# A change to a kernel

A Trainium2 kernel in Tile. Each change is traced through the code before it is run; then its result is given, and at the end why.

## The inputs

From the reference program:

~~~python
D_MODEL = 1024
BATCH = 1
SEQ = 2048
DEPTH = 1
MLA_HEADS = 8
Q_LORA_RANK = 256
KV_LORA_RANK = 256
QK_NOPE_DIM = 64
QK_ROPE_DIM = 32
V_HEAD_DIM = 64
ROPE_THETA = 10000.0
Q_BLOCK = 128
SWA_HEADS = 8
SWA_KV_HEADS = 2
SWA_HEAD_DIM = 64
WINDOW = 128
BAND_BLOCK = 128
MIX_WIDTH = MLA_HEADS * V_HEAD_DIM + SWA_HEADS * SWA_HEAD_DIM
IN_SPLITS = (Q_LORA_RANK, KV_LORA_RANK, QK_ROPE_DIM,
             SWA_HEADS * SWA_HEAD_DIM, SWA_KV_HEADS * SWA_HEAD_DIM, SWA_KV_HEADS * SWA_HEAD_DIM)
IN_WIDTH = sum(IN_SPLITS)
D_FF = 2816
CONV_WIDTH = 3
LN_EPS = 1e-5
RMS_EPS = 1e-6
DEEPNORM_ALPHA = (2.0 * DEPTH) ** 0.25
DEEPNORM_BETA = (8.0 * DEPTH) ** -0.25
NEG_BIG = -1e30
kernel_name = "hybrid_mla_swa_convffn_deepnorm"
_drawn_inputs = setup_inputs
def setup_inputs(seed: int = 0) -> dict:
    key = jax.random.key(seed)
    ks = jax.random.split(key, 20)
    f32 = jnp.float32
    def nrm(k, shape, scale):
        return jax.random.normal(k, shape, f32) * scale
    x = jax.random.normal(ks[0], (BATCH, SEQ, D_MODEL), f32)
    positions = jnp.broadcast_to(jnp.arange(SEQ, dtype=jnp.int32)[None, :], (BATCH, SEQ))
    return {
        "x": x,
        "positions": positions,
        "w_in": nrm(ks[1], (D_MODEL, IN_WIDTH), D_MODEL ** -0.5),
        "q_norm_g": 1.0 + nrm(ks[2], (Q_LORA_RANK,), 0.02),
        "w_q_b": nrm(ks[3], (Q_LORA_RANK, MLA_HEADS * (QK_NOPE_DIM + QK_ROPE_DIM)), Q_LORA_RANK ** -0.5),
        "kv_norm_g": 1.0 + nrm(ks[4], (KV_LORA_RANK,), 0.02),
        "w_kv_b": nrm(ks[5], (KV_LORA_RANK, MLA_HEADS * (QK_NOPE_DIM + V_HEAD_DIM)), KV_LORA_RANK ** -0.5),
        "swa_sinks": nrm(ks[6], (SWA_HEADS,), 0.5),
        "w_o": nrm(ks[7], (MIX_WIDTH, D_MODEL), MIX_WIDTH ** -0.5) * DEEPNORM_BETA,
        "ln1_g": 1.0 + nrm(ks[8], (D_MODEL,), 0.02),
        "ln1_b": nrm(ks[9], (D_MODEL,), 0.02),
        "w_up": nrm(ks[10], (D_MODEL, 2 * D_FF), D_MODEL ** -0.5),
        "conv_w": nrm(ks[11], (CONV_WIDTH, 1, 2 * D_FF), CONV_WIDTH ** -0.5),
        "conv_b": nrm(ks[12], (2 * D_FF,), 0.02),
        "w_down": nrm(ks[13], (D_FF, D_MODEL), D_FF ** -0.5) * DEEPNORM_BETA,
        "ln2_g": 1.0 + nrm(ks[14], (D_MODEL,), 0.02),
        "ln2_b": nrm(ks[15], (D_MODEL,), 0.02),
    }
def setup_inputs(seed=0):
    import zlib
    import numpy as np
    out = dict(_drawn_inputs(seed))
    spreads = {}
    factors = {'q_norm_g': 8.0,
     'kv_norm_g': 8.0,
     'swa_sinks': 21.689,
     'ln1_g': 2.852,
     'ln1_b': 2.734,
     'conv_b': 6.418,
     'ln2_g': 8.252,
     'ln2_b': 8.231}
    for name, (base, spread) in spreads.items():
        noise = np.random.default_rng([zlib.crc32(name.encode()), seed]).standard_normal(out[name].shape)
        drawn = base * np.exp(spread * noise) if base else spread * noise
        out[name] = __import__('jax').numpy.asarray(drawn.astype(out[name].dtype))
    for name, factor in factors.items():
        out[name] = (out[name] * factor).astype(out[name].dtype)
    return out
~~~

## The kernel

This version passes the check below. Parts that the changes do not touch are left out, as marked.

~~~python
import math
from contextlib import ExitStack
import numpy as np
import concourse.bacc as bacc
import concourse.bass as bass
import concourse.tile as tile
from concourse import mybir
from concourse.bass_utils import run_bass_kernel_spmd
from concourse.masks import make_identity
F32 = mybir.dt.float32
F32R = mybir.dt.float32r
I32 = mybir.dt.int32
# ... lines 13 to 15 left out
PSUM = bass.MemoryType.PSUM
DRAM = bass.MemoryType.DRAM
P = 128
S = 2048
D = 1024
NT = S // P
KD = D // P
# ... lines 23 to 33 left out
W = 128
DFF = 2816
NF = DFF // P
W_IN = 1312
TH = S // 2
NTH = TH // P
KH = KD // 2
NP = NF // 2
# ... lines 42 to 47 left out
PASSES = ((0, 0), (0, 1), (1, 0))
# ... lines 49 to 55 left out
class Mla:
# ... lines 57 to 59 left out
        self.pts, self.outs, self.late = {}, {}, []
# ... lines 61 to 70 left out
        self.sm = pool("a_s", 4)
        self.ptp = pool("a_pt", 6)
        self.psS = pool("aS", 2, space=PSUM)
        self.psT = pool("aT", 3, space=PSUM)
# ... lines 75 to 83 left out
    def pool_split(self, dst, t, n):
        nc = self.nc
        stg = self.sm.tile([P, 512], F32, name="stg", bufs=2)[0:n]
        sv = stg if len(dst[0].shape) == 2 else stg.rearrange("p (k q) -> p k q", k=4)
# ... lines 88 to 92 left out
        t = (ps or self.psT).tile([P, 512], F32, name="T")
# ... lines 94 to 104 left out
    def prep_k(self, h, c, ps=None):
# ... lines 106 to 116 left out
    def prep_q(self, h, c, ps=None):
# ... lines 118 to 121 left out
        t = self.psT.tile([P, 512], F32, name="T")
# ... lines 123 to 131 left out
    def values(self, h, c, g):
# ... lines 133 to 136 left out
        pt = self.pts.pop((h, c, g))
# ... lines 138 to 142 left out
    def values_out(self, h, c):
# ... lines 144 to 146 left out
        up = self.sm.tile([64, 512], F32, name="ovu", bufs=2)
# ... lines 148 to 152 left out
    def period(self, cur, prev, av, extra):
        nc = self.nc
        if cur:
# ... lines 156 to 170 left out
            sums = self.sm.tile([P, 2], F32, name="sums")
# ... lines 172 to 190 left out
        late, self.late = self.late, []
# ... lines 192 to 212 left out
    def ahead(self):
# ... lines 214 to 238 left out
        for n in range(6):
            hf = n % 2
            if n < 4:
                cs = slice(hf * 512, (hf + 1) * 512)
                src, dst = k.a["w_o"][n // 2 * P:(n // 2 + 1) * P, cs], weight_half(n // 2, cs)
            else:
                ks = slice(hf * 4, hf * 4 + 4)
                src, dst = k.mixT[hf * 512:(hf + 1) * 512, 0:P].rearrange("(k p) t -> p k t", p=P), mixed_half(ks)
# ... lines 247 to 285 left out
class Kern:
# ... lines 287 to 309 left out
    def consts(self, pool):
        nc = self.nc
        self.ident = pool.tile([P, P], F32, name="ident")
        make_identity(nc, self.ident)
        self.cw = pool.tile([P, 4, 2 * NF], F32, name="cw")
# ... lines 315 to 319 left out
    def positions(self, pool, stack, ps):
# ... lines 321 to 324 left out
        part = tmp.tile([NT, 2, P], I32, name="pos_part")
# ... lines 326 to 329 left out
        pp = ps.tile([P, 512], F32, name="T")
# ... lines 331 to 347 left out
        for _ in range(4):
# ... lines 349 to 355 left out
        stt = nc.vector.scalar_tensor_tensor
# ... lines 357 to 376 left out
    def pools(self, stack):
        return lambda name, bufs, **k: stack.enter_context(
            self.tc.tile_pool(name=name, bufs=bufs, reuse_waits="tile", **k))
# ... lines 380 to 395 left out
    def load_m(self, i):
        n = TILES[i]
        self.ms[i] = self.mio.tile([P, KD, P], F32, name="m")
        src = self.mixT[:, n * P:(n + 1) * P].rearrange("(k p) t -> p k t", p=P)
# ... lines 400 to 408 left out
    def project(self, mla, keep, heads_pool):
        nc, tc, a = self.nc, self.tc, self.a
        wide = ExitStack()
        with ExitStack() as st:
# ... lines 413 to 416 left out
            psT = pool("psT", 2, space=PSUM)
# ... lines 418 to 442 left out
                t = psT.tile([P, 512], F32, name="T")
# ... lines 444 to 450 left out
            sm = pool("p1s", 2)
            start = ExitStack()
            wst = self.pools(start)("p1w", 4)
# ... lines 454 to 466 left out
                gp = psT.tile([P, 512], F32, name="T")
# ... lines 468 to 521 left out
                t = psT.tile([P, 512], F32, name="T")
# ... lines 523 to 543 left out
                t = psT.tile([P, 512], F32, name="T")
# ... lines 545 to 554 left out
                t = psT.tile([P, 512], F32, name="T")
# ... lines 556 to 561 left out
            def heads(n):
# ... lines 563 to 590 left out
                for j in range(2):
                    hs = slice(4 * j, 4 * j + 4)
# ... lines 593 to 598 left out
            def distances(n):
# ... lines 600 to 605 left out
                nc.vector.tensor_scalar(d, pw[:, 0, 0:nk], self.pcol[:, 0, n:n + 1], 65536.0, op0=ALU.subtract, op1=ALU.mult)
                nc.vector.scalar_tensor_tensor(d, pw[:, 1, 0:nk], self.pcol[:, 1, n:n + 1], d, op0=ALU.subtract, op1=ALU.add)
# ... lines 608 to 611 left out
                if n < NT - 1:
# ... lines 613 to 615 left out
            def window_p(n, g, d):
# ... lines 617 to 621 left out
                sl = slice(lo % 4, lo % 4 + nb)
                s = st8[n, g] = big.tile([P, 4, 384], F32, name="s", bufs=2)
                mx = sm.tile([P, 4], F32, name="mx")
                for j in range(4):
# ... lines 626 to 629 left out
                    nc.vector.scalar_tensor_tensor(s[:, j, 0:nk], d, -8.0 * slope, sp[:, 0:nk], op0=ALU.mult, op1=ALU.add)
                    if j % 2:
                        nc.vector.reduce_max(mx[:, j - 1:j + 1], s[:, j - 1:j + 1, 0:nk], axis=AX.X)
                    if j == 1:
                        yield
                hs = slice(g * 4, g * 4 + 4)
                nm = sm.tile([P, 4], F32, name="nm")
                nc.vector.tensor_max(nm, mx, sink8[:, hs])
                nc.vector.tensor_scalar(nm, nm, -0.125, 1.0, op0=ALU.mult, op1=ALU.mult)
                es = sm.tile([P, 4], F32, name="es")
                nc.vector.tensor_add(es, sink[:, hs], nm)
                sums = sm.tile([P, 4], F32, name="sums")
                for j in range(4):
                    nc.scalar.activation(s[:, j, 0:nk], s[:, j, 0:nk], AF.Exp, bias=nm[:, j:j + 1], scale=0.125,
                                         accum_out=sums[:, j:j + 1])
                nc.scalar.activation(es, es, AF.Exp)
                nc.vector.tensor_add(sums, sums, es)
                rec = sm.tile([P, 4], F32, name="rec")
                nc.vector.reciprocal(rec, sums)
                for j in range(4):
                    nc.gpsimd.tensor_scalar(s[:, j, 0:nk], s[:, j, 0:nk], rec[:, j:j + 1], 1.0, op0=ALU.mult, op1=ALU.mult)
            def window_o(n):
# ... lines 652 to 654 left out
                def weights(g, b):
                    assert (f"p{g}", n) in done
                    t = psT.tile([P, 512], F32, name="T")
                    for j in range(4):
                        nc.tensor.transpose(out=t[:, j * P:(j + 1) * P], in_=st8[n, g][:, j, b * P:(b + 1) * P],
                                            identity=self.ident)
                    pT = pTs[g, b] = [sm.tile([P, 512], F32R, name=f"pT{i}", bufs=2) for i in range(2)]
                    nc.scalar.copy(pT[0], t)
                    nc.vector.tensor_sub(pT[1], t, pT[0].bitcast(F32))
                def values(g, b):
# ... lines 665 to 670 left out
                    if b == hi - lo - 1:
                        oT = sm.tile([64, 4, P], F32, name="oT", bufs=1)
                        ov = oT.rearrange("p h t -> p (h t)")
                        nc.scalar.copy(ov, ovs[g][64:128])
# ... lines 675 to 678 left out
                for i, gb in enumerate(todo):
                    weights(*gb)
                    if i > 0:
                        values(*todo[i - 1])
                    yield
                values(*todo[-1])
            gens, done = {}, set()
            def do(token, n):
                name, off = token[:2], int(token[2:] or 0)
                m = n + off + (1 if name in ("la", "sq", "sk") else -1 if name in ("wo", "p0", "p1", "ds") else 0)
                if name in ("s0", "s1", "s2"):
                    split_group(int(name[1]))
                    done.add(name)
                elif name in ("x0", "x1"):
                    if m + 2 < NT and (name, m) not in gens:
                        gens[name, m] = x_parts(m + 2, int(name[1]))
                elif m < 0 or m >= NT:
# ... lines 696 to 699 left out
                elif name in ("k0", "k1", "k2", "k3"):
                    c = int(name[1])
                    mla.prep_k(0, c, psT)
# ... lines 703 to 705 left out
                elif name == "q0":
                    mla.prep_q(0, 0, psT)
                elif name == "cl":
                    wide.close()
# ... lines 710 to 713 left out
                else:
# ... lines 715 to 717 left out
                    if next(gens[name, m], gens) is gens:
                        done.add((name, m))
# ... lines 720 to 723 left out
            with tc.manual_schedule(engines={mybir.EngineType.PE}):
                for token in SECOND:
                    if token == "ps":
                        self.positions(cst, start, psT)
# ... lines 728 to 732 left out
                start.close()
                big = pool("p1b", 2)
                for n in range(NT - 2):
                    if n == 1:
                        self.conv_columns(conv, psT)
                    for token in STEADY:
                        do(token, n)
                    if n == 0:
                        conv = self.load_conv(sm)
                for token in LAST:
                    do(token, NT - 2)
# ... lines 744 to 746 left out
    def rows_rstd(self, pool, st, tag, act=False):
# ... lines 748 to 751 left out
        nc.vector.tensor_scalar(ve, mv[:, 1:2], LN_EPS, 1.0, op0=ALU.add, op1=ALU.mult)
        y = self.rsqrt_start(pool, ve, 1, tag)
        yield
# ... lines 755 to 762 left out
    def norm(self, pool, st, r, g, b, tag, cut=D):
        nc = self.nc
        mu, rstd = yield from self.rows_rstd(pool, st, tag, cut < D)
        nb = pool.tile([P, 1], F32, name=tag + "nb")
        if cut < D:
# ... lines 768 to 772 left out
        yield
        nc.gpsimd.tensor_mul(r, r, g)
        if cut < D:
            nc.gpsimd.tensor_add(r[:, cut:], r[:, cut:], b[:, cut:])
        yield
        if cut < D:
            yield
        nc.vector.tensor_add(r[:, 0:cut], r[:, 0:cut], b[:, 0:cut])
    def norm_last(self, pool, st, r, g, b, tag, cut):
        nc = self.nc
        mu, rstd = yield from self.rows_rstd(pool, st, tag)
        nb = pool.tile([P, 1], F32, name=tag + "nb")
        nc.vector.tensor_scalar(nb, mu, rstd, -1.0, op0=ALU.mult, op1=ALU.mult)
        v, w = r[:, 0:cut], r[:, cut:]
        nc.scalar.activation(w, w, AF.Identity, scale=rstd, bias=nb)
        nc.vector.scalar_tensor_tensor(v, v, mu, g[:, 0:cut], op0=ALU.subtract, op1=ALU.mult)
        nc.gpsimd.tensor_mul(w, w, g[:, cut:])
        nc.vector.scalar_tensor_tensor(v, v, rstd, b[:, 0:cut], op0=ALU.mult, op1=ALU.add)
        nc.gpsimd.tensor_add(w, w, b[:, cut:])
# ... lines 792 to 798 stand in the diff
            pool = self.pools(stack)
            cst = pool("o_c", 1)
            sm = pool("o_s", 3)
            mp = pool("o_m", 2)
            yp = pool("o_y", 1)
            psT = pool("oT", 4, space=PSUM)
            psM = pool("oM", 4, space=PSUM)
            g1 = cst.tile([P, D], F32, name="g1")
            b1 = cst.tile([P, D], F32, name="b1")
            nc.scalar.dma_start(out=g1, in_=a["ln1_g"].unsqueeze(0).to_broadcast([P, D]))
            nc.scalar.dma_start(out=b1, in_=a["ln1_b"].unsqueeze(0).to_broadcast([P, D]))
            mhs = {0: [self.m0[:, j] for j in range(2)]}
            def split(i):
                if i < NT:
                    m = self.ms.pop(i)
                    mhs[i] = [mp.tile([P, D], F32R, name=f"mh{j}").rearrange("p (k t) -> p k t", k=KD) for j in range(2)]
                    nc.scalar.copy(mhs[i][0], m)
                    nc.vector.tensor_sub(mhs[i][1], m, mhs[i][0].bitcast(F32))
            first, late = {}, []
# ... lines 818 to 858 stand in the diff
                    o = psM.tile([P, 512], F32, name="M")
                    cs = slice(hf * 512, (hf + 1) * 512)
                    self.mm3(o, KD, lambda k, i: mh[i][:, k], lambda k, i: wo[k][:, i, cs])
                    nc.vector.scalar_tensor_tensor(r[:, cs], r[:, cs], ALPHA, o, op0=ALU.mult, op1=ALU.add)
                    nc.vector.bn_stats(out=st[:, hf], in_=r[:, cs])
                for _ in self.norm(sm, st, r, g1, b1, "n1"):
# ... lines 865 to 883 stand in the diff
        self.ops[i] = [self.op[i > 2].tile([P, KH, 512], F32R, name=f"y{i}{p}") for p in range(2)]
        for q in range(2):
            t = self.oys.pop((hf, i, q))
# ... lines 887 to 902 stand in the diff
        for i in range(4):
            src = self.a["conv_w"][i, 0] if i < 3 else self.a["conv_b"]
            self.nc.sync.dma_start(out=stg[:, i], in_=src.rearrange("(t p) -> t p", p=P))
        return stg
    def conv_columns(self, stg, ps):
        nc = self.nc
        t = ps.tile([P, 512], F32, name="T")
        for i in range(4):
# ... lines 911 to 928 stand in the diff
            with tc.manual_schedule(engines=None):
                tail = self.up_products(ep, psU)
                opsB.close()
# ... lines 932 to 938 stand in the diff
        self.braw[i, k] = t
    def split_b(self, i, k):
        nc = self.nc
        r = self.braw.pop((i, k))
# ... lines 943 to 950 stand in the diff
        nc.scalar.copy(t[:, 0], v)
# ... lines 952 to 1088 stand in the diff
                araw[u] = ap.tile([P, NP, P], F32, name="araw")
                nc.sync.dma_start(out=araw[u], in_=self.hS[self.DOWN[i][0], p // 4, p % 4])
        def split_a(u):
            if u >= len(units):
                return
            i, p = units[u]
            t = araw.pop(u)
            if p == 3 and self.DOWN[i][0] in patch:
                nc.scalar.copy(t[:, :, P - 1:P], patch[self.DOWN[i][0]].unsqueeze(2))
# ... lines 1098 to 1134 stand in the diff
            rows = self.out[0, n * P:(n + 1) * P]
            st = self.stats(sm, "n2")
            for q in range(2):
                nc.vector.bn_stats(out=st[:, q], in_=acc[:, q * 512:(q + 1) * 512])
            if p == 7 and r == 0:
                cut = 768
                yield from self.norm_last(sm, st, acc, g2, b2, "n2", cut)
                nc.sync.dma_start(out=rows[:, 0:cut], in_=acc[:, 0:cut])
                nc.scalar.dma_start(out=rows[:, cut:], in_=acc[:, cut:])
                return
# ... lines 1145 to 1150 stand in the diff
            if u == 8:
                nc.sync.dma_start(out=g2, in_=a["ln2_g"].unsqueeze(0).to_broadcast([P, D]))
                nc.sync.dma_start(out=b2, in_=a["ln2_b"].unsqueeze(0).to_broadcast([P, D]))
            split_a(u + 1)
            norms = [it for it in norms if next(it, norms) is not norms]
            d = psD.tile([P, 512], F32, name="D")
            for k in range(NP):
                for x, (l, r) in enumerate(PASSES):
                    nc.tensor.matmul(d, lhsT=As[u][l][:, k], rhs=self.Bs[i, k][:, r], start=(k == 0 and x == 0),
                                     stop=(k == NP - 1 and x == 2))
            del As[u]
            if i < 6:
                for k in {1: (0, 1), 2: (2, 3), 3: (4, 5), 4: (6, 7), 5: (8, 9), 6: (10,)}.get(p, ()):
                    self.split_b(i + 1, k)
                for k in {0: (0, 1), 1: (2, 3), 2: (4, 5), 3: (6, 7), 4: (8, 9), 5: (10,)}.get(p, ()):
                    self.load_b(i + 1, k)
            for r, c, neg in self.DOWN[i][2]:
                v = accs[p, r][:, c * 512:(c + 1) * 512]
                if (p, r, c) in begun:
                    (nc.vector.tensor_sub if neg else nc.vector.tensor_add)(v, v, d)
# ... lines 1171 to 1178 stand in the diff
    def run(self):
        with ExitStack() as st:
            pool = self.top = self.pools(st)
            cst = pool("cst", 1)
            dr = st.enter_context(self.tc.tile_pool(name="scratch", bufs=1, space=DRAM))
            self.qkv = dr.tile([H, S, 256], F32, name="qkv")
            self.mixT = dr.tile([D, S], F32, name="mixT")
# ... lines 1186 to 1191 stand in the diff
            self.ffn()
INS = ["x", "positions", "w_in", "q_norm_g", "w_q_b", "kv_norm_g", "w_kv_b", "swa_sinks", "w_o", "ln1_g", "ln1_b",
       "w_up", "conv_w", "conv_b", "w_down", "ln2_g", "ln2_b"]
def build(arrays):
    nc = bacc.Bacc("TRN2", target_bir_lowering=False, num_devices=1, dynamic_dma_scratch_size=1024)
    aps = {}
    for name in INS:
        v = arrays[name]
        aps[name] = nc.dram_tensor(f"in_{name}", v.shape, mybir.dt.from_np(v.dtype), kind="ExternalInput").ap()
    out = nc.dram_tensor("out", (1, S, D), F32, kind="ExternalOutput").ap()
# ... lines 1202 to 1204 left out
def kernel(**inputs):
    arrays = {name: np.ascontiguousarray(inputs[name]) for name in INS}
    nc = build(arrays)
    r = run_bass_kernel_spmd(nc, [{f"in_{k}": v for k, v in arrays.items()}], core_ids=[0])
    return r.results[0]["out"]
~~~

## The check

Each version is built for the chip and then run in the instruction-level simulator with its race detector on. The run must end, and the outputs must be finite and agree with the reference within bounds. A version can fail by a data race, a semaphore race, a deadlock, NaN or inf, wrong values, a read of memory that it has not written, or a refusal by the build. The simulator fills memory that was never written with NaN and refuses most reads of bytes that still belong to an earlier tile. Tile gives a tile its slot at its first write; tiles of one tag take their slots in the order in which the code first writes them, while other ready work may be reordered; a deadlock over slots is found when the kernel is built.

## Change 1, to the kernel above

~~~diff
--- before.py
+++ after.py
@@ -792,7 +792,7 @@
     def out_proj(self):
         nc, tc, a, wo = self.nc, self.tc, self.a, self.wo
         with ExitStack() as stack:
-            self.wst = self.top("w_st", 1)
+            self.open_weights()
             self.opsA = ExitStack()
             self.op = [self.pools(self.opsA)("y_a", 1)]
             self.ops = [None] * 7
@@ -818,41 +818,22 @@
             self.oys, self.raws = {}, []
             self.pieces = [(hf, i, q) for hf in range(2) for i in range(7) for q in range(2)]
             def combine(n, y):
-                hf, r, j = n // 8, n % 8 // 4, n % 4
-                ps = []
-                for q in range(2):
-                    t = psT.tile([P, 512], F32, name="T")
-                    for i in range(4):
-                        k = q * 4 + i
-                        nc.tensor.transpose(out=t[:, i * P:(i + 1) * P], in_=y[:, k * P:(k + 1) * P], identity=self.ident)
-                    ps.append(t)
                 sv = lambda name: yp.tile([P, 512], F32, name=name)
-                if r == 0:
-                    a11, a12 = sv("a11"), sv("a12")
-                    nc.scalar.copy(a11, ps[0])
-                    nc.scalar.copy(a12, ps[1])
-                    first[hf, j] = a11, a12
-                    put = {0: a11, 1: a12}
+                ps = [psT.tile([P, 512], F32, name="T") for _ in range(2)]
+                if n % 8 // 4 == 0:
+                    first[n % 4] = sv("a11"), sv("a12")
+                    self.combine(n, y, ps, *first[n % 4])
                 else:
-                    a11, a12 = first.pop((hf, j))
-                    c21, a22, s1, s2 = [sv(v) for v in ("c21", "a22", "s1", "s2")]
-                    s3, s4 = c21, a12
-                    nc.scalar.copy(c21, ps[0])
-                    nc.scalar.copy(a22, ps[1])
-                    nc.vector.tensor_add(s1, ps[1], c21)
-                    nc.gpsimd.tensor_tensor(s3, a11, c21, op=ALU.subtract)
-                    nc.vector.tensor_sub(s2, s1, a11)
-                    nc.gpsimd.tensor_tensor(s4, a12, s2, op=ALU.subtract)
-                    put = {2: s2, 3: s1, 4: s3, 5: a22, 6: s4}
-                for i, v in put.items():
-                    nc.sync.dma_start(out=self.yS[hf, i, :, :, j * P:(j + 1) * P], in_=v.rearrange("p (k t) -> p k t", k=KH))
+                    self.combine(n, y, ps, *first.pop(n % 4), *[sv(v) for v in ("c21", "a22", "s1", "s2")])
             for i, n in enumerate(TILES):
                 ts = slice(n * P, (n + 1) * P)
                 split(i + 1)
+                if i == NT - 2:
+                    self.first_weights()
                 if i + 2 < NT:
                     self.load_m(i + 2)
                 mh = mhs.pop(i)
-                r = yp.tile([P, D], F32, name="yt", bufs=3)
+                r = self.staging() if i >= NT - 2 else yp.tile([P, D], F32, name="yt", bufs=3)
                 st = self.stats(sm, "n1")
                 nc.scalar.dma_start(out=r, in_=a["x"][0, ts, :])
                 for hf in range(2):
@@ -865,19 +846,59 @@
                     pass
                 nc.sync.dma_start(out=self.y[ts, :], in_=r)
                 late.append((n, r))
-                if i > 0:
+                if i > 1:
                     combine(*late.pop(0))
                 if 10 <= i < 13:
                     self.load_ops(2)
                     self.split_op(0, i - 10)
-            combine(*late.pop(0))
-            self.load_ops(3)
-            for f in (0, NP):
-                self.load_w(f)
+                if i == 11:
+                    for m in range(2):
+                        self.load_w(m, 0)
+                        self.load_w(m, 1)
+            self.late = late
+            self.load_ops(2)
+    def combine(self, n, y, ps, a11, a12, c21=None, a22=None, s1=None, s2=None):
+        nc = self.nc
+        hf, j = n // 8, n % 4
+        for q in range(2):
+            for i in range(4):
+                k = q * 4 + i
+                nc.tensor.transpose(out=ps[q][:, i * P:(i + 1) * P], in_=y[:, k * P:(k + 1) * P], identity=self.ident)
+        if c21 is None:
+            nc.scalar.copy(a11, ps[0])
+            nc.scalar.copy(a12, ps[1])
+            put = {0: a11, 1: a12}
+        else:
+            nc.scalar.copy(c21, ps[0])
+            nc.scalar.copy(a22, ps[1])
+            nc.vector.tensor_add(s1, ps[1], c21)
+            nc.vector.tensor_sub(c21, a11, c21)
+            nc.vector.tensor_sub(s2, s1, a11)
+            nc.vector.tensor_sub(a12, a12, s2)
+            put = {2: s2, 3: a22, 4: c21, 5: s1, 6: a12}
+        for i, v in put.items():
+            nc.sync.dma_start(out=self.yS[hf, i, :, :, j * P:(j + 1) * P], in_=v.rearrange("p (k t) -> p k t", k=KH))
+    OFF = (0, 2, 3, 5, 6, 8, 11)
+    UNITS = 5
+    def open_weights(self):
+        w = self.wst = self.top("w_st", 1)
+        self.FS = [f for i in range(NP) for f in (i, i + NP)] * 2
+        self.prods = {7 * n + o: (n, s) for n in range(2 * NF) for s, o in enumerate(self.OFF)}
+        self.rank = {t: i for i, t in enumerate(sorted(self.prods))}
+        self.r = [[w.tile([P, 2, 512], F32, name=f"r{q}{m}") for m in range(2)] for q in range(2)]
+        self.u = [w.tile([P, 2, 512], F32R, name=f"u{i}") for i in range(3)]
+        self.Tt = [w.tile([P, 2, 512], F32, name="T0")]
+        self.hb = w.tile([P, 2, NF], F32, name="hb")
+    def more_weights(self, pool):
+        self.up = pool
+        self.u += [pool.tile([P, 2, 512], F32R, name=f"u{i}") for i in range(3, self.UNITS)]
+        self.Tt += [pool.tile([P, 2, 512], F32, name="T1"), pool.tile([P, 512], F32, name="T2")]
+    def staging(self):
+        return self.wst.tile([P, D], F32, name="oy", bufs=4)
     def load_ops(self, n):
-        for _ in range(n):
+        for _ in range(min(n, len(self.pieces))):
             hf, i, q = v = self.pieces.pop(0)
-            self.oys[v] = self.wst.tile([P, D], F32, name="oy", bufs=3).rearrange("p (k t) -> p k t", k=2)
+            self.oys[v] = self.staging().rearrange("p (k t) -> p k t", k=2)
             self.nc.sync.dma_start(out=self.oys[v], in_=self.yS[hf, i, :, 2 * q:2 * q + 2])
     def split_op(self, hf, i):
         nc = self.nc
@@ -887,16 +908,48 @@
             hi, lo = [v[:, 2 * q:2 * q + 2] for v in self.ops[i]]
             nc.scalar.copy(hi, t)
             nc.vector.tensor_sub(lo, t, hi.bitcast(F32))
-    def load_w(self, f):
-        raw = []
+    def load_w(self, n, q):
         src = self.a["w_up"].rearrange("(k p) c -> p k c", p=P)
-        for q in range(2):
-            t = self.wst.tile([P, 2, KH, P], F32, name="raw", bufs=4)
-            for g in range(2):
-                c0 = (f + g * NF) * P
-                self.nc.sync.dma_start(out=t[:, g], in_=src[:, q * KH:(q + 1) * KH, c0:c0 + P])
-            raw.append(t.rearrange("p g k c -> p g (k c)"))
-        self.raws.append(raw)
+        for g in range(2):
+            if n < NF or q or not g:
+                c0 = (self.FS[n] + g * NF) * P
+                self.nc.sync.dma_start(out=self.r[q][n % 2][:, g].rearrange("p (k c) -> p k c", k=KH),
+                                       in_=src[:, q * KH:(q + 1) * KH, c0:c0 + P])
+    def sum_of(self, n, i):
+        if i == 3:
+            return self.Tt[2]
+        return self.Tt[n % 2 if i == 1 else 0 if i == 2 else 1][:, 0 if i == 1 else 1]
+    def make_sum(self, n, i):
+        nc = self.nc
+        v = self.sum_of(n, i)
+        if n < NF:
+            (b11, b12), (b21, b22) = [[self.r[q][n % 2][:, g] for g in range(2)] for q in range(2)]
+            t1, t2 = (self.sum_of(n, i - 1), None) if i == 2 else (None, self.sum_of(n, 2))
+            x, y = ((b12, b11), (b22, t1), (b22, b12), (t2, b21))[i - 1]
+            nc.vector.tensor_sub(v, x, y)
+            nc.sync.dma_start(out=self.tS[n, i - 1], in_=v)
+    def fetch_sum(self, n, i):
+        if NF <= n < 2 * NF:
+            self.nc.sync.dma_start(out=self.sum_of(n, i), in_=self.tS[n - NF, i - 1])
+    def unit(self, t, part):
+        if t not in self.prods:
+            return
+        nc = self.nc
+        n, s = self.prods[t]
+        w = self.u[self.rank[t] % self.UNITS]
+        v = (self.r[0][n % 2][:, 0], self.r[1][n % 2][:, 0], None, None, None, None, self.r[1][n % 2][:, 1])[s]
+        if v is None:
+            v = self.sum_of(n, {2: 2, 3: 4, 4: 3, 5: 1}[s])
+        if part == 0:
+            nc.scalar.copy(w[:, 0], v)
+        else:
+            nc.vector.tensor_sub(w[:, 1], v, w[:, 0].bitcast(F32))
+    def first_weights(self):
+        for i in (1, 2):
+            self.make_sum(0, i)
+        for t in self.OFF[:3]:
+            self.unit(t, 0)
+            self.unit(t, 1)
     def load_conv(self, pool):
         stg = pool.tile([P, 2, 384], F32, name="pw", bufs=1).rearrange("p a b -> p (a b)")[0:2 * NF, 0:512]
         stg = stg.rearrange("p (i c) -> p i c", i=4)
@@ -911,18 +964,18 @@
             nc.tensor.transpose(out=t[:, i * P:i * P + 2 * NF], in_=stg[:, i], identity=self.ident[0:2 * NF, 0:2 * NF])
         nc.vector.tensor_copy(self.cw, t.rearrange("p (i c) -> p i c", i=4)[:, :, 0:2 * NF])
     DOWN = ((1, ((0, 0, 0),), ((1, 0, 0), (1, 1, 1))),
-            (4, ((1, 1, 0),), ((0, 0, 1), (0, 1, 0))),
             (0, ((0, 0, 0), (1, 1, 0)), ((0, 0, 0), (1, 1, 0))),
             (2, ((0, 1, 0), (1, 1, 1)), ((0, 1, 0), (1, 1, 0))),
             (3, ((1, 0, 0), (0, 0, 1)), ((0, 0, 0), (1, 0, 0))),
             (5, ((0, 0, 0), (0, 1, 0)), ((1, 1, 0),)),
+            (4, ((1, 1, 0),), ((0, 0, 1), (0, 1, 0))),
             (6, ((1, 0, 0), (1, 1, 0)), ((0, 0, 0),)))
     def ffn(self):
         nc, tc, a = self.nc, self.tc, self.a
         with ExitStack() as weights, ExitStack() as down, ExitStack() as psD_stack:
             ups, opsB, psU_stack = ExitStack(), ExitStack(), ExitStack()
             self.op.append(self.pools(opsB)("y_b", 1))
-            self.wp = self.pools(weights)("u_w", 1, side="right")
+            self.more_weights(self.pools(weights)("u_w", 1, side="right"))
             ep = self.pools(ups)("u_e", 1, side="right")
             psU = self.pools(psU_stack)("U", 2, space=PSUM)
             self.braw, self.Bs = {}, {}
@@ -932,7 +985,7 @@
                 self.opsA.close()
                 self.down_products(self.pools(down), ups, psU_stack, self.pools(psD_stack), tail)
     def load_b(self, i, k):
-        t = self.wst.tile([P, 2, 512], F32, name="oy", bufs=3)
+        t = self.staging().rearrange("p (a c) -> p a c", a=2)
         for q, (r, c, _) in enumerate(self.DOWN[i][1]):
             row = (r * NP + k) * P
             self.nc.sync.dma_start(out=t[:, q], in_=self.a["w_down"][row:row + P, c * 512:(c + 1) * 512])
@@ -943,8 +996,10 @@
         if i % 2:
             t = self.bp.tile([P, 2, 512], F32R, name="B")
         else:
-            name, bufs = ("raw", 4) if k < 4 else ("T", 2) if k < 6 else ("u", 5)
-            t = (self.wst if k < 4 else self.wp).tile([P, 2, 512], F32R, name=name, bufs=bufs)
+            last = sorted(self.rank)[-5:]
+            u = [self.u[self.rank[t] % self.UNITS] for t in last]
+            v = ("r00", "r01", "r10", u[0], "T0", "T1", u[1], u[2], "r11", u[3], u[4])[k]
+            t = (self.up if v == "T1" else self.wst).tile([P, 2, 512], F32R, name=v) if isinstance(v, str) else v
         v = r[:, 0]
         if len(self.DOWN[i][1]) > 1:
             (nc.vector.tensor_sub if self.DOWN[i][1][1][2] else nc.vector.tensor_add)(v, v, r[:, 1])
@@ -952,137 +1007,146 @@
         nc.vector.tensor_sub(t[:, 1], v, t[:, 0].bitcast(F32))
         self.Bs[i, k] = t
     def up_products(self, ep, psU):
-        nc, wp, cw = self.nc, self.wp, self.cw
-        FS = [f for i in range(NP) for f in (i, i + NP)]
-        steps = [(hf, n, s) for hf in range(2) for n in range(NF) for s in range(7)]
-        BANKS = (("X", 1), ("Y", 1), ("X", 0), ("W", 1), ("X", 0), ("Z", 1), ("W", 0))
-        AHEAD = 4
+        nc, cw = self.nc, self.cw
+        N = 2 * NF
+        END = 7 * (N - 1) + self.OFF[-1]
+        BANKS = (("X", 1), ("Y", 1), ("X", 0), ("Z", 1), ("X", 0), ("W", 1), ("W", 0))
         hr = [ep.tile([P, HW], F32, name=f"hr{g}") for g in range(2)]
         edge = ep.tile([P, NF, 2, 2], F32, name="edge")
         for v in hr:
             nc.gpsimd.memset(v[:, 0:2], 0.0)
             nc.gpsimd.memset(v[:, HW - 2:HW], 0.0)
-        self.hb = self.wst.tile([P, 2, NF], F32, name="hb")
-        T, units, hs, bk = {}, {}, {}, {}
+        bk, ev, cgs, hs = {}, {}, {}, {}
         lo_t, hi_t = slice(2, 514), slice(514, 1026)
-        def sums(b):
-            r = self.raws.pop(0)
-            t = [wp.tile([P, 2, 512], F32, name="T", bufs=2) for _ in range(2)]
-            sub = nc.vector.tensor_sub
-            sub(t[0][:, 0], r[0][:, 1], r[0][:, 0])
-            sub(t[0][:, 1], r[1][:, 1], t[0][:, 0])
-            sub(t[1][:, 0], r[1][:, 1], r[0][:, 1])
-            sub(t[1][:, 1], t[0][:, 1], r[1][:, 0])
-            T[b] = [r[0][:, 0], r[1][:, 0], t[0][:, 1], t[0][:, 0], t[1][:, 0], t[1][:, 1], r[1][:, 1]]
-        def unit(g):
-            b, s = divmod(g, 7)
-            if g < len(steps):
-                if s == 0:
-                    sums(b)
-                w = units[g] = wp.tile([P, 2, 512], F32R, name="u", bufs=5)
-                nc.scalar.copy(w[:, 0], T[b][s])
-                nc.vector.tensor_sub(w[:, 1], T[b][s], w[:, 0].bitcast(F32))
-        def copy_out(name, bank):
-            v = ep.tile([P, 512], F32, name=name)
-            nc.scalar.copy(v, bank)
-            return v
-        def center(hf, f, g):
+        t1, t2 = slice(1, 513), slice(513, 1025)
+        def copy_out(n, name, bufs=1):
+            v = ev[n, name] = ep.tile([P, 512], F32, name=name, bufs=bufs)
+            nc.scalar.copy(v, bk[n, "X"])
+        def center(n, g):
+            hf, f = n // NF, self.FS[n]
             if hf:
                 nc.scalar.copy(hr[g][:, 0:2], edge[:, f, g])
             c = g * NF + f
-            o = ep.tile([P, TH + 1], F32, name="cg" if g == 0 else "h", bufs=1 if g == 0 else 2)
+            o = ep.tile([P, TH + 1], F32, name="cg" if g == 0 else "h", bufs=2 if g == 0 else 3)
+            (cgs if g == 0 else hs)[n] = o
             nc.scalar.activation(o, hr[g][:, 1:TH + 2], AF.Identity, scale=cw[:, 1, c:c + 1], bias=cw[:, 3, c:c + 1])
             if hf == 0:
                 nc.scalar.copy(edge[:, f, g], hr[g][:, TH:TH + 2])
-            return o
-        def taps(f, g, o):
-            c = g * NF + f
-            stt = nc.vector.scalar_tensor_tensor
-            stt(o, hr[g][:, 0:TH + 1], cw[:, 0, c:c + 1], o, op0=ALU.mult, op1=ALU.add)
-            stt(o, hr[g][:, 2:TH + 3], cw[:, 2, c:c + 1], o, op0=ALU.mult, op1=ALU.add)
-        def epilogue(hf, n, bk):
-            f = FS[n]
-            s1 = copy_out("s1", bk["X"])
-            yield
-            nc.vector.tensor_add(hr[0][:, lo_t], s1, bk["Y"])
-            yield
-            u2 = copy_out("U2", bk["X"])
-            yield
-            yield
-            u3 = copy_out("U3", bk["X"])
-            nc.vector.tensor_add(hr[1][:, hi_t], u3, bk["W"])
-            yield
-            nc.vector.tensor_sub(hr[0][:, hi_t], u3, bk["Z"])
-            cg = center(hf, f, 0)
-            yield
-            taps(f, 0, cg)
-            nc.vector.tensor_add(hr[1][:, lo_t], u2, bk["W"])
-            yield
-            h = hs[n % 2] = center(hf, f, 1)
-            nc.scalar.activation(cg, cg, AF.Gelu)
-            yield
-            taps(f, 1, h)
-            yield
-            nc.vector.tensor_mul(h, h, cg)
+        def tap(n, g, i):
+            c = g * NF + self.FS[n]
+            o = hs[n] if g else cgs[n]
+            nc.vector.scalar_tensor_tensor(o, hr[g][:, i:TH + 1 + i], cw[:, i, c:c + 1], o, op0=ALU.mult, op1=ALU.add)
+        def keep_column(n):
+            hf, f = n // NF, self.FS[n]
             col = 0 if hf else 512
-            nc.scalar.copy(self.hb[:, hf, f:f + 1], h[:, col:col + 1])
-            yield
-            if n % 2:
-                a, b = hs[0], hs[1]
-                t1, t2 = slice(1, 513), slice(513, 1025)
-                out = [(2, a[:, t1]), (3, b[:, t2])]
-                for i, op, v, w in ((0, nc.vector.tensor_add, a[:, t1], b[:, t2]), (1, nc.vector.tensor_add, a[:, t2], b[:, t2]),
-                                    (4, nc.vector.tensor_add, a[:, t1], b[:, t1]), (5, nc.vector.tensor_sub, a[:, t2], a[:, t1]),
-                                    (6, nc.vector.tensor_sub, b[:, t1], b[:, t2])):
-                    o = ep.tile([P, 512], F32, name="gs", bufs=3)
-                    op(o, v, w)
-                    out.append((i, o))
-                    while out:
-                        i, v = out.pop(0)
-                        nc.sync.dma_start(out=self.hS[i, hf, :, :, n // 2, :].rearrange("j p t -> p j t"),
-                                          in_=v.rearrange("p (j t) -> p j t", j=4))
-        for g in range(AHEAD):
-            unit(g)
-        live = []
-        for g, (hf, n, s) in enumerate(steps):
-            if s == 1:
-                live.append(epilogue(hf, n, bk))
-            live = [it for it in live if next(it, live) is not live]
-            unit(g + AHEAD)
-            if s == 3 and g + 14 < len(steps):
-                self.load_w(FS[(n + 2) % NF])
-            if g < 4:
-                self.split_op(0, g + 3)
-                self.load_ops((2, 2, 1, 0)[g])
-            t = g - 7 * (NF - 1)
-            if t == 0:
-                self.load_ops(3)
-            if 2 <= t < 9:
-                self.split_op(1, t - 2)
-                self.load_ops(min(2, len(self.pieces)))
-            if hf == 1 and n == NF - 1:
-                for k in {3: (0, 1), 4: (2, 3), 5: (4, 5), 6: (6, 7)}.get(s, ()):
-                    self.split_b(0, k)
-                for k in {1: (0, 1, 2), 3: (3, 4), 4: (5, 6), 5: (7, 8), 6: (9, 10)}.get(s, ()):
-                    self.load_b(0, k)
-            if s == 0:
-                bk = {}
-            bank, new = BANKS[s]
-            if new:
-                bk[bank] = psU.tile([P, 512], F32, name=bank)
-            w, o = units.pop(g), self.ops[s]
-            for k in range(KH):
-                for i, (l, r) in enumerate(PASSES):
-                    nc.tensor.matmul(bk[bank], lhsT=w[:, l, k * P:(k + 1) * P], rhs=o[r][:, k],
-                                     start=bool(new) and k == 0 and i == 0, stop=k == KH - 1 and i == 2,
-                                     skip_group_check=True)
-        return live
+            nc.scalar.copy(self.hb[:, hf, f:f + 1], hs[n][:, col:col + 1])
+        def put(n, i, v):
+            nc.sync.dma_start(out=self.hS[i, n // NF, :, :, n % NF // 2, :].rearrange("j p t -> p j t"),
+                              in_=v.rearrange("p (j t) -> p j t", j=4))
+        def sums(n, i):
+            if n % 2 == 0:
+                return
+            a, b = hs[n - 1], hs[n]
+            if i == 0:
+                put(n, 2, a[:, t1])
+                put(n, 3, b[:, t2])
+            k, op, v, w = ((0, ALU.add, a[:, t1], b[:, t2]), (1, ALU.add, a[:, t2], b[:, t2]), (4, ALU.add, a[:, t1], b[:, t1]),
+                           (5, ALU.subtract, a[:, t2], a[:, t1]), (6, ALU.subtract, b[:, t1], b[:, t2]))[i]
+            o = ep.tile([P, 512], F32, name="gs", bufs=4)
+            nc.vector.tensor_tensor(o, v, w, op=op)
+            put(n, k, o)
+        def add(g, cols, n, name, bank, op=nc.vector.tensor_add):
+            op(hr[g][:, cols], ev[n, name], bk[n, bank])
+        FIRST = {1: lambda n: copy_out(n, "s1"), 4: lambda n: copy_out(n, "U2", 2), 7: lambda n: copy_out(n, "U3"),
+                 6: lambda n: add(0, lo_t, n, "s1", "Y"), 8: lambda n: add(0, hi_t, n, "U3", "Z", nc.vector.tensor_sub),
+                 9: lambda n: add(1, hi_t, n, "U3", "W"), 12: lambda n: add(1, lo_t, n, "U2", "W")}
+        SUMS = {-3: 1, -2: 2, -1: 3, 0: 4}
+        FETCH = ((-6, 2), (-4, 4), (-3, 1), (-3, 3))
+        REST = {9: lambda n: center(n, 0), 10: lambda n: tap(n, 0, 0), 11: lambda n: tap(n, 0, 2),
+                12: lambda n: nc.scalar.activation(cgs[n], cgs[n], AF.Gelu), 13: lambda n: center(n, 1),
+                14: lambda n: tap(n, 1, 0), 15: lambda n: tap(n, 1, 2),
+                16: lambda n: nc.vector.tensor_mul(hs[n], hs[n], cgs[n]), 17: keep_column}
+        GS = {17: 0, 19: 1, 20: 2, 24: 3, 26: 4}
+        def due(table, t):
+            for o in table:
+                n, m = divmod(t - o, 7)
+                if m == 0 and 0 <= n < N:
+                    yield o, n
+        def steps(t):
+            for o, n in due(FIRST, t):
+                FIRST[o](n)
+            for o, n in due(SUMS, t):
+                if (n, o) not in ((0, -3), (0, -2)):
+                    self.make_sum(n, SUMS[o])
+            for o, i in FETCH:
+                n, m = divmod(t - o, 7)
+                if m == 0:
+                    self.fetch_sum(n, i)
+            for o, n in due((-14, -5), t):
+                if n > 1:
+                    self.load_w(n, o == -5)
+            if t + 4 > self.OFF[2]:
+                self.unit(t + 4, 0)
+            if t + 3 > self.OFF[2]:
+                self.unit(t + 3, 1)
+            for o, n in due(REST, t):
+                REST[o](n)
+            for o, n in due(GS, t):
+                sums(n, GS[o])
+        def finish_rows(t):
+            if t == 7:
+                v = self.late_a = ep.tile([P, TH + 1], F32, name="h", bufs=3)
+                n, y = self.late.pop(0)
+                ps = [psU.tile([P, 512], F32, name=b) for b in "YZ"]
+                self.combine(n, y, ps, v[:, 0:512], v[:, 512:1024])
+            if t == 10:
+                v = self.late_a
+                n, y = self.late.pop(0)
+                ps = [psU.tile([P, 512], F32, name=b) for b in "YZ"]
+                c21, s1, s2 = [ep.tile([P, 512], F32, name="gs", bufs=4) for _ in range(3)]
+                self.combine(n, y, ps, v[:, 0:512], v[:, 512:1024], c21, y[:, 0:512], s1, s2)
+        self.make_sum(0, 3)
+        for t in range(END + 1):
+            steps(t)
+            finish_rows(t)
+            for i, at in ((3, 1), (4, 3), (5, 5), (6, 8)):
+                if t == at:
+                    self.split_op(0, i)
+                    self.load_ops(2 if i < 6 else 0)
+            h = t - 7 * (NF - 1)
+            if h == 0:
+                self.load_ops(4)
+            if h - 2 in self.OFF:
+                self.split_op(1, self.OFF.index(h - 2))
+                self.load_ops(2)
+            e = t - 7 * (N - 1)
+            for k in {1: (0,), 2: (1,), 3: (2,), 5: (3,), 6: (4,), 7: (5,), 8: (6,), 9: (7,), 10: (8,), 11: (9,)}.get(e, ()):
+                self.split_b(0, k)
+            for k in {0: (0, 1, 2, 3), 1: (4,), 2: (5,), 3: (6,), 5: (7,), 6: (8,), 7: (9,), 8: (10,)}.get(e, ()):
+                self.load_b(0, k)
+            if t in self.prods:
+                n, s = self.prods[t]
+                bank, new = BANKS[s]
+                if new:
+                    bk[n, bank] = psU.tile([P, 512], F32, name=bank)
+                w, o = self.u[self.rank[t] % self.UNITS], self.ops[s]
+                for k in range(KH):
+                    for i, (l, r) in enumerate(PASSES):
+                        nc.tensor.matmul(bk[n, bank], lhsT=w[:, l, k * P:(k + 1) * P], rhs=o[r][:, k],
+                                         start=bool(new) and k == 0 and i == 0, stop=k == KH - 1 and i == 2,
+                                         skip_group_check=True)
+        def tail():
+            for t in range(END + 1, 7 * (N - 1) + max(GS) + 1):
+                steps(t)
+                yield
+        return tail()
     def down_products(self, pool, ups, psU_stack, psum, tail):
         nc, a = self.nc, self.a
         ap = pool("d_a", 2)
         self.bp = pool("d_b", NP)
+        yps = [pool("d_y", 1)]
         units = [(i, p) for i in range(7) for p in range(8)]
-        araw, As = {}, {}
+        araw, As, patch = {}, {}, {}
         def load_a(u):
             if u < len(units):
                 i, p = units[u]
@@ -1098,37 +1162,30 @@
             As[u] = [ap.tile([P, NP, P], F32R, name=f"a{q}") for q in range(2)]
             nc.scalar.copy(As[u][0], t)
             nc.vector.tensor_sub(As[u][1], t, As[u][0].bitcast(F32))
-        load_a(0)
-        load_a(1)
-        split_a(0)
-        for k in (8, 9, 10):
-            self.split_b(0, k)
-        while tail:
-            tail = [it for it in tail if next(it, tail) is not tail]
-        sv, hc = [[self.hb[:, w, q * NP:(q + 1) * NP] for q in range(2)] for w in range(2)]
-        pt = self.wst.tile([P, 5, NP], F32, name="patch")
-        patch = {}
-        for q, (i, u, v, op) in enumerate(((0, sv[0], hc[1], ALU.add), (1, hc[0], hc[1], ALU.add), (3, hc[1], None, None),
-                                           (5, hc[0], sv[0], ALU.subtract), (6, sv[1], hc[1], ALU.subtract))):
-            patch[i] = pt[:, q]
-            if v is None:
-                nc.gpsimd.tensor_copy(pt[:, q], u)
-            else:
-                nc.gpsimd.tensor_tensor(pt[:, q], u, v, op=op)
-        ups.close()
-        psU_stack.close()
-        yp = pool("d_y", 1)
-        sm = pool("d_m", 2)
-        psD = psum("D", 8, space=PSUM)
+        def patches():
+            sv, hc = [[self.hb[:, w, q * NP:(q + 1) * NP] for q in range(2)] for w in range(2)]
+            pt = self.wst.tile([P, 5, NP], F32, name="patch")
+            for q, (i, u, v, op) in enumerate(((0, sv[0], hc[1], ALU.add), (1, hc[0], hc[1], ALU.add), (3, hc[1], None, None),
+                                               (5, hc[0], sv[0], ALU.subtract), (6, sv[1], hc[1], ALU.subtract))):
+                patch[i] = pt[:, q]
+                if v is None:
+                    nc.gpsimd.tensor_copy(pt[:, q], u)
+                else:
+                    nc.gpsimd.tensor_tensor(pt[:, q], u, v, op=op)
         accs, begun, norms = {}, set(), []
         def load_acc(p):
             for r in range(2):
                 n = p // 4 * 8 + r * 4 + p % 4
-                accs[p, r] = yp.tile([P, D], F32, name=f"acc{n}")
+                accs[p, r] = yps[p // 4].tile([P, D], F32, name=f"acc{n}")
                 nc.sync.dma_start(out=accs[p, r], in_=self.y[n * P:(n + 1) * P, :])
+        load_a(0)
+        load_a(1)
         load_acc(0)
-        g2 = yp.tile([P, D], F32, name="g2")
-        b2 = yp.tile([P, D], F32, name="b2")
+        split_a(0)
+        self.split_b(0, 10)
+        next(tail)
+        psU_stack.close()
+        psD = psum("D", 8, space=PSUM)
         def finish(p, r):
             acc = accs[p, r]
             n = p // 4 * 8 + r * 4 + p % 4
@@ -1145,6 +1202,16 @@
             yield from self.norm(sm, st, acc, g2, b2, "n2")
             nc.sync.dma_start(out=rows, in_=acc)
         for u, (i, p) in enumerate(units):
+            if u < 2:
+                for _ in range((8, 99)[u]):
+                    next(tail, None)
+            if u == 2:
+                patches()
+                ups.close()
+                yps.append(pool("d_z", 1))
+                sm = pool("d_m", 2)
+                g2 = yps[1].tile([P, D], F32, name="g2")
+                b2 = yps[1].tile([P, D], F32, name="b2")
             load_a(u + 2)
             if i == 0 and p < 7:
                 load_acc(p + 1)
@@ -1171,8 +1238,8 @@
                 else:
                     begun.add((p, r, c))
                     nc.vector.scalar_tensor_tensor(v, v, ALPHA, d, op0=ALU.mult, op1=ALU.subtract if neg else ALU.add)
-            if i >= 5:
-                norms.append(finish(p, 1 if i == 5 else 0))
+            if i in (4, 6):
+                norms.append(finish(p, 1 if i == 4 else 0))
                 norms = [it for it in norms if next(it, norms) is not norms]
         while norms:
             norms = [it for it in norms if next(it, norms) is not norms]
@@ -1186,6 +1253,7 @@
             self.y = dr.tile([S, D], F32, name="y")
             self.yS = dr.tile([2, 7, P, KH, 512], F32, name="yS")
             self.hS = dr.tile([7, 2, 4, P, NP, P], F32, name="hS")
+            self.tS = dr.tile([NF, 4, P, 512], F32, name="tS")
             self.prow = dr.tile([2, S], F32, name="prow")
             self.consts(cst)
             self.mixing()
~~~

### Trace

1. Hunks in order.
   - `out_proj` opens the weights with `open_weights()`. `combine` becomes a method with `s1` and `a22` swapped between `yS` indices 3 and 5. Rows i >= 14 go to tag `oy` (now 4 bufs), two rows stay in `self.late`, and weights load at i == 11.
   - New fixed tiles `r00..r11`, `u0..u4`, `T0..T2`; sums spill to DRAM `tS`.
   - `DOWN` is reordered, and `split_b` reuses weight tiles.
   - `up_products` becomes time tables over t.
   - `down_products` interleaves the tail, opens pool `d_y` earlier and adds pool `d_z`, and finishes rows at i 4 and 6.

2. Do operands still match weights? Old sums per s: b11, b21, t2, t1, t3, t4, b22, with operands a11, a12, s2, s1, s3, a22, s4. New `unit` maps `{2: 2, 3: 4, 4: 3, 5: 1}[s]`, so s=3 is t4 and s=5 is t1, while `put = {2: s2, 3: a22, 4: c21, 5: s1, 6: a12}`. The pairs t4·a22 and t1·s1 survive. `BANKS` puts s=3 in Z and s=5, 6 in W, so each product keeps its bank. In `make_sum`, i=1 is b12-b11, i=2 is b22-t1, i=3 is b22-b12, i=4 is t2-b21: equal to the old ones.

3. Product times 7n + (0,2,3,5,6,8,11) are distinct mod 7. Start: 0,2,3,5,6,7,8,9; then one per step; end: ...303,304,305,306,307,309,312. Unit T is written at T-4 and T-3 into slot rank % 5. Steady: rank-5 is T-5, whose matmul is already issued. T=7: the old user is t=0, written at 3. T=309: the old user is 303, written at 305. T=312: the old user is 304, written at 308. `first_weights` covers T=0,2,3 in ranks 0..2, and three `u` tiles exist then. T=5 gets its halves at steps 1 and 2.

4. Sums against overwrites. For n, the sums come at 7n-3, -2, -1, 0. `T0[:,1]` (sum 2) was last read by n-1 at 7n-7 (sum 4, and unit part 1), and the fetch comes at 7n-6. `T1[:,1]` (sum 4) was last read at 7n-5, fetch 7n-4. `T2` was last read at 7n-4, fetch 7n-3. Sum 1 alternates tiles. For n=0, sums 1 and 2 come early, `self.make_sum(0, 3)` precedes the loop, and sum 4 runs at t=0. Each `tS[n - NF]` was written 154 steps before. Closed.

5. `load_w(n, 0)` at 7n-14 follows n-2's last use of `r[0]` (sum 3 at 7(n-2)-1). `load_w(n, 1)` at 7n-5 is 7(n-2)+9; the s=6 unit ends at +8. First need of `r[1]` is 7n-2. For n >= 22 the skipped half is q=0, g=1 (b12), read only by sums that are now fetched.

6. Epilogue. X is copied at 1 (after 0), 4 (after 3) and 7 (after 6); Y is read at 6, Z at 8, W at 9 (only s=5) and 12 (after 11). These are the old partial sums. `hr0` is written at 6 and 8 and read at 9..11; next write 13. `hr1` is written at 9 and 12, read at 13..15; next 16. `s1` lives 1..6, `U2` 4..12 with 2 bufs, `U3` 7..9, `cg` 9..16 with 2 bufs. `h` for n-1 and n is read until 26 and h(n+2) starts at 27: three bufs suffice.

7. Late rows. Does the pair share j? `TILES` is left out, but the old `a11` with one buffer makes it likely that (n, n+4) are adjacent, so the last two likely form a pair. Y order: n0 (2), late (7), n1 (9), late (10): n0 was read at 6, and the t=7 tile is done before t=10. Z: n0 (5), late (7), late (10), n1 (12): n0 was read at 8. `late_a` takes an `h` slot released at t=10, before h1 and h2 need it. Reusing `y[:, 0:512]` follows the transposes by tracked access.

8. `oy`, 4 slots: rows 14 and 15 plus two pieces. At t=1, 3, 5 each `split_op` frees two before two loads; t=8 splits op 6. Slots come from a free pool, so the held rows do not block. At i=10 the combined rows are 0..8; hf=0 being the first eight rests on unseen `TILES`. For hf 1: `load_ops(4)` at h=0, split s at OFF[s]+2, after the last use at OFF[s] and before 7+OFF[s].

9. `split_b(0,k)`. The last five products are 305, 306, 307, 309, 312. k=3 takes 305's tile at e=5 (t=306), k=6 takes 306's at e=8, k=7 307's at e=9, k=9 309's at e=11, k=10 312's after the loop. r10 is taken at e=3; its s=6 unit for n=42 ended at e=1. T0 at e=6 and T1 at e=7: the last read of sum 1 is e=5. r11 at e=10: last read e=8. `load_b` never exceeds four pending.

10. Tail. The loop ends at 312; `next(tail)` runs t=313, the last PSUM read (W at +12), then `psU_stack.close()`. 14 steps remain: 8 at u=0, the rest at u=1. `load_a(3)` is still hf 0; `load_a(4)` at u=2 follows. `patches()` at u=2 precedes `split_a(3)`. `load_acc(4)` at u=3 finds `yps[1]`. In `DOWN`, r=1 gets its last product at index 4 and r=0 at 6, matching `i in (4, 6)`.

11. Space, limit about 229376-1024=228352. Weights `w_st`: 16384+12288+4096+192+16384+224=49568; `u_w` 14336; `u_e` about 45600; `y_a`+`y_b` 114688: 224192, plus about 1344 printed constants = 225536. Down phase: 49568+14336+45600+33792+45056+32768=221120, plus constants 222464. `out_proj`: 1344+49568+49152+8192+16384+24576+65536 (wo)+8192 (m0)=222944 before `o_s` and the `m` pool. A single 4096-byte `m` buffer fits by about 1.3 KB less `o_s`; two would not, if m0 has its own bytes. The `m` pool's declaration is left out, so this total cannot be formed.

12. New operands: the vector adds take one PSUM input at most; GpSimd touches only SBUF in `patches`; DMA touches none of PSUM.

13. No ordering, slot or value fault is met. The riskiest new access is `split_b` writing over `u` tiles, closed by the e tables trailing each last product. The remaining risk is `out_proj` space, resting on unseen lines. The forecast is a pass, with a build refusal for space as the main alternative.

Verdict before the run: it passes the check (chance of passing: 70 in 100).

### Result

The version passed the check. It also gave the right result on a Trainium2 chip.

## Why change 1 passed

A near version read memory that it had not written, or went out of bounds:

~~~text
RuntimeError: Attempt to read data for sbuf tensor T2_17721 (id: 2491) accessed memory that's potentially conflicting with
  - kT1_15987 (line 102, 
~~~

From that version to this one:

~~~diff
--- before.py
+++ after.py
@@ -1106,4 +1106,5 @@
                 c21, s1, s2 = [ep.tile([P, 512], F32, name="gs", bufs=4) for _ in range(3)]
                 self.combine(n, y, ps, v[:, 0:512], v[:, 512:1024], c21, y[:, 0:512], s1, s2)
+        self.make_sum(0, 3)
         for t in range(END + 1):
             steps(t)
~~~

The place that could most easily break is the prologue of the time tables. `SUMS = {-3: 1, -2: 2, -1: 3, 0: 4}` makes sum 3 of weight n at t = 7n - 1. For n = 0 that is t = -1, which `for t in range(END + 1)` never reaches. Sums 1 and 2 of n = 0 come from `first_weights`, and sum 4 comes at t = 0. Only `self.make_sum(0, 3)` before the loop writes sum 3 of n = 0.

Its first reader besides the store inside `make_sum` is the unit for product 6, where `self.prods[6]` is (0, 4) and `{2: 2, 3: 4, 4: 3, 5: 1}[s]` selects sum 3, held in `self.Tt[2]`, the tile named "T2". `steps(2)` calls `self.unit(6, 0)` and reads it.

The near version lacks exactly that line. Its first write of T2 would be sum 3 of n = 1 at t = 6, after the read at t = 2. The message names a read of `T2_17721` that conflicts with the older tile `kT1_15987`, which fits a T2 never yet written. The same line also stores `tS[0, 2]`, which `fetch_sum(22, 3)` reads at t = 151. The deciding rule, that most reads of a tile need a write of that tile first, comes from the message and the stated check; the schedule comes from the code.

The trace in hindsight. The forecast was right. Step 4 decided it: it placed sums 1 and 2 early, noted that `self.make_sum(0, 3)` precedes the loop, and put sum 4 at t = 0. It did not name step 2 as the first read by a unit.

Step 4 is false in "Each `tS[n - NF]` was written 154 steps before". That holds for sum 1 only; in the steady part sums 2 and 4 are written 150 steps before the fetch and sum 3 152. The order still holds.

Steps 7 and 8 rested on the left-out `TILES`. Step 11 rested on left-out pools and on an assumed limit. The build settles that the space suffices, and the passing run settles that the late pair works.

To carry over. When straight code becomes a table of time offsets with negative entries, list for n = 0 every entry that falls before the loop's first t, and find the line that does each one before its first reader.
